# A change to a kernel

A Trainium2 kernel in Tile. Each change is traced through the code before it is run; then its result is given, and at the end why.

## The inputs

From the reference program:

~~~python
D_MODEL = 2048
BATCH = 1
SEQ = 512
DEPTH = 1
CTX_LEN = 256
GRID_W = 64
N_DIR = 2
MIX_WIDTH = D_MODEL
GLA_HEADS = 4
GLA_WIDTH = MIX_WIDTH // 2
GLA_DV = GLA_WIDTH // GLA_HEADS
GLA_DK = GLA_DV // 2
GLA_LR = 16
GLA_NORMALIZER = 16.0
MLSTM_HEADS = 4
MLSTM_WIDTH = MIX_WIDTH - GLA_WIDTH
MLSTM_DV = MLSTM_WIDTH // MLSTM_HEADS
MLSTM_DK = MLSTM_DV // 2
CHUNK = 64
D_FF = 128 * ((8 * D_MODEL // 3 + 127) // 128)
CONV_K = 3
EPS = 1e-6
PROJ_SIZES = (GLA_HEADS * GLA_DK, GLA_HEADS * GLA_DK, GLA_WIDTH, GLA_WIDTH, GLA_LR,
              MLSTM_HEADS * MLSTM_DK, MLSTM_HEADS * MLSTM_DK, MLSTM_WIDTH, MLSTM_WIDTH,
              N_DIR * 2 * MLSTM_HEADS)
PROJ_WIDTH = sum(PROJ_SIZES)
PROJ_SPLITS = tuple(int(s) for s in np.cumsum(PROJ_SIZES)[:-1])
kernel_name = 'hymba_gla_mlstm_convffn_prefix_block'
_drawn_inputs = setup_inputs
def setup_inputs(seed: int = 0) -> dict:
    key = jax.random.key(seed)
    ks = jax.random.split(key, 20)
    f32 = jnp.float32
    L = DEPTH
    def nrm(k, shape, s):
        return jax.random.normal(k, shape, f32) * s
    gate_base = jnp.array([0.0, 3.0], f32)[None, None, :, None]
    return {
        'x': nrm(ks[0], (BATCH, SEQ, D_MODEL), 1.0),
        'c': nrm(ks[1], (BATCH, D_MODEL), 1.0),
        'ctx': nrm(ks[2], (BATCH, CTX_LEN, D_MODEL), 1.0),
        'c_ctx': nrm(ks[3], (D_MODEL,), 1.0),
        'w_mod': nrm(ks[4], (L, D_MODEL, 6 * D_MODEL), D_MODEL ** -0.5),
        'b_mod': nrm(ks[5], (L, 6 * D_MODEL), 0.01),
        'g_norm1': 1.0 + nrm(ks[6], (L, D_MODEL), 0.05),
        'g_norm2': 1.0 + nrm(ks[7], (L, D_MODEL), 0.05),
        'w_in': nrm(ks[8], (L, D_MODEL, PROJ_WIDTH), D_MODEL ** -0.5),
        'gla_w_lr': nrm(ks[9], (L, N_DIR, GLA_LR, GLA_HEADS * GLA_DK), GLA_LR ** -0.5),
        'gla_b_lr': nrm(ks[10], (L, N_DIR, GLA_HEADS * GLA_DK), 0.1),
        'mlstm_b_gate': gate_base + nrm(ks[11], (L, N_DIR, 2, MLSTM_HEADS), 0.1),
        'gla_g_norm': 1.0 + nrm(ks[12], (L, GLA_DV), 0.05),
        'mlstm_g_norm': 1.0 + nrm(ks[13], (L, MLSTM_DV), 0.05),
        'w_out': nrm(ks[14], (L, MIX_WIDTH, D_MODEL), MIX_WIDTH ** -0.5),
        'w_up': nrm(ks[15], (L, D_MODEL, 2 * D_FF), D_MODEL ** -0.5),
        'conv_w': nrm(ks[16], (L, CONV_K, CONV_K, D_FF), 1.0 / CONV_K),
        'conv_b': nrm(ks[17], (L, D_FF), 0.01),
        'w_down': nrm(ks[18], (L, D_FF, D_MODEL), D_FF ** -0.5),
        'g_final': 1.0 + nrm(ks[19], (D_MODEL,), 0.05),
    }
def setup_inputs(seed=0):
    import zlib
    import numpy as np
    out = dict(_drawn_inputs(seed))
    spreads = {}
    factors = {'b_mod': 2.802,
     'gla_b_lr': 2.848,
     'gla_g_norm': 3.113,
     'mlstm_g_norm': 4.485,
     'conv_b': 21.515}
    for name, (base, spread) in spreads.items():
        noise = np.random.default_rng([zlib.crc32(name.encode()), seed]).standard_normal(out[name].shape)
        drawn = base * np.exp(spread * noise) if base else spread * noise
        out[name] = __import__('jax').numpy.asarray(drawn.astype(out[name].dtype))
    for name, factor in factors.items():
        out[name] = (out[name] * factor).astype(out[name].dtype)
    return out
~~~

## The kernel

This version passes the check below.

~~~python
from contextlib import ExitStack, nullcontext
import numpy as np
import concourse.bacc as bacc
import concourse.bass as bass
import concourse.tile as tile
from concourse import mybir
from concourse._compat import with_exitstack
from concourse.bass_utils import run_bass_kernel_spmd
F32 = mybir.dt.float32
F32R = mybir.dt.float32r
U8 = mybir.dt.uint8
AF = mybir.ActivationFunctionType
ALU = mybir.AluOpType
PSUM = bass.MemoryType.PSUM
P = 128
D = 2048
KT = D // P
KP = KT // 2
T = 512
TJ = T // P
TC = 256
CJ = TC // P
H = 4
DK = 128
DV = 256
ROWS, GW = 8, 64
FF = 5504
NF = FF // P
EPS = 1e-6
SCALE = DK ** -0.5
DECAY = 1.0 / 16.0
LEVELS = [1, 2, 4, 8, 16, 32, 64]
QUADS = [4] * 10 + [3]
GROUPS = [[0, 1], [2, 3], [4, 5], [6, 7], [8, 9, 10]]
GLA_COLS = {"q": 0, "k": 512, "v": 1024, "g": 2048, "lr": 3072}
ML_COLS = {"q": 3088, "k": 3600, "v": 4112, "g": 5136, "lr": 6160}
C_ID, C_LS, C_US, C_SEG = (P * i for i in range(4))
C_SA = C_SEG + T
C_ONE = C_SA + 32
C_END = C_ONE + 1
def constants():
    c = np.zeros((P, C_END), np.float32)
    i = np.arange(P)
    c[:, C_ID : C_ID + P] = np.eye(P)
    c[:, C_LS : C_LS + P] = i[:, None] > i[None, :]
    c[:, C_US : C_US + P] = i[:, None] < i[None, :]
    c[:, C_SEG : C_SEG + T] = np.arange(T) % P > 0
    c[:, C_SA : C_SA + 32] = i[:, None] % 32 == np.arange(32)[None, :]
    c[:, C_ONE] = 1.0
    return c
def masks():
    m = np.zeros((P, len(LEVELS), P), np.float32)
    a, z = np.arange(P)[:, None], np.arange(P)[None, :]
    for n, b in enumerate(LEVELS):
        m[:, n, :] = (a // (2 * b) == z // (2 * b)) & (a // b != z // b)
    return m
@with_exitstack
def block_kernel(ctx: ExitStack, tc: tile.TileContext, a: dict, out: bass.AP):
    nc = tc.nc
    V, S, G, PE = nc.vector, nc.scalar, nc.gpsimd, nc.tensor
    def pool(stack, name, bufs=1, space=None):
        if space is None:
            return stack.enter_context(tc.tile_pool(name=name, bufs=bufs))
        return stack.enter_context(tc.tile_pool(name=name, bufs=bufs, space=space))
    def sub(o, x, y):
        V.tensor_tensor(out=o, in0=x, in1=y, op=ALU.subtract)
    def mul(o, x, y):
        V.tensor_tensor(out=o, in0=x, in1=y, op=ALU.mult)
    def add(o, x, y):
        V.tensor_tensor(out=o, in0=x, in1=y, op=ALU.add)
    def split(hi, lo, x):
        S.copy(hi, x)
        sub(lo, x, hi.bitcast(F32))
    def mm3(o, ah, al, bh, bl, start, stop, **kw):
        PE.matmul(o, ah, bh, start=start, stop=False, **kw)
        PE.matmul(o, ah, bl, start=False, stop=False, **kw)
        PE.matmul(o, al, bh, start=False, stop=stop, **kw)
    keep = pool(ctx, "keep")
    cst = keep.tile([P, C_END], F32, name="cst")
    cols = keep.tile([P, 148], F32, name="cols")
    msk = keep.tile([P, len(LEVELS), P], U8, name="msk")
    csil = keep.tile([P, KT], F32, name="csil")
    modc = {n: keep.tile([P, KT], F32, name=f"mod{n}") for n in (2, 3, 4, 5)}
    wraw = pool(ctx, "wraw", 4)
    whi = pool(ctx, "whi", 2)
    wlo = pool(ctx, "wlo", 2)
    actp = pool(ctx, "actp")
    yp = pool(ctx, "yp")
    psA = pool(ctx, "psA", 6, PSUM)
    psB = pool(ctx, "psB", 2, PSUM)
    def cc(off, n=P, p=P):
        return cst[0:p, off : off + n]
    ident = cc(C_ID)
    ones = cst[:, C_ONE : C_ONE + 1].to_broadcast([P, P])
    gn1, gn2, gnf, gnh = cols[:, 0:16], cols[:, 16:32], cols[:, 128:144], cols[:, 144:148]
    bmod = cols[:, 32:128]
    def acc(name, shape=(P, T)):
        return psA.tile(list(shape), F32, name=name, tag="acc")
    def psb(name, shape=(P, T)):
        return psB.tile(list(shape), F32, name=name, tag="psb")
    def ytile(k, name, shape=(P, T)):
        return yp.tile(list(shape), F32, name=name, tag=f"y{k}")
    def acttile(k, part, name):
        return actp.tile([P, T], F32R, name=name, tag=f"a{part}{k}")
    def rsqrt(v, t, o):
        S.activation(t, v, AF.Ln)
        S.activation(o, t, AF.Exp, scale=-0.5)
        mul(t, o, o)
        mul(t, t, v)
        V.tensor_scalar(out=t, in0=t, scalar1=-0.5, scalar2=1.5, op0=ALU.mult, op1=ALU.add)
        mul(o, o, t)
    def mean_eps(v, ps, n):
        V.tensor_scalar(out=v, in0=ps, scalar1=1.0 / n, scalar2=EPS, op0=ALU.mult, op1=ALU.add)
    fillers = []
    loads = [0]
    def load_split(src, name, n=2, w=512):
        raw = wraw.tile([P, n, w], F32, name=f"raw_{name}", tag="raw")
        hi = whi.tile([P, n, w], F32R, name=f"hi_{name}", tag="hi")
        lo = wlo.tile([P, n, w], F32R, name=f"lo_{name}", tag="lo")
        nc.sync.dma_start(raw, src)
        with tc.high_priority():
            split(hi, lo, raw)
        loads[0] += 1
        for _ in range(1 + loads[0] % 2):
            if fillers:
                fillers.pop(0)()
        return hi, lo
    def unit(src, name, xh, xl, n=4):
        accs = [acc(f"{name}_{i}") for i in range(n)]
        for kp in range(KP):
            wh, wl = load_split(src[kp], f"{name}_{kp}", w=P * n)
            for i in range(n):
                for kk in range(2):
                    k = 2 * kp + kk
                    mm3(accs[i], wh[:, kk, P * i : P * i + P], wl[:, kk, P * i : P * i + P],
                        xh[k], xl[k], k == 0, k == KT - 1)
        return accs
    def mod_rows(region, n):
        name = f"m{region}_{n}"
        bank = psb(f"ps_{name}")
        ps, pc = bank[:, 0:256], bank[:, 256:260].rearrange("p (b c) -> p b c", c=2)
        for q in range(4):
            pl = mraw if q < 2 else wraw
            raw = pl.tile([P, 4, 256], F32, name=f"raw_{name}_{q}", tag="raw")
            nc.sync.dma_start(raw, a["w_mod1"][8 * region + n, q])
            for g in range(4):
                PE.matmul(ps[32 * g : 32 * g + 32, :], cact[:, 4 * q + g, :], raw[:, g, :],
                          start=(q == 0), stop=(q == 3), skip_group_check=True)
        rows = tmp.tile([P, 256], F32, name=f"rows_{name}", tag="rows")
        with tc.high_priority():
            S.copy(rows, ps)
        for b in range(2):
            ins = PE.matmul(pc[:, b, :], rows[:, P * b : P * b + P], cc(C_SA, 2), start=True, stop=True)
        return pc, ins.ins
    def mod_chunk(region, n, kp, parts):
        name = f"m{region}_{n}_{kp}"
        raw = wraw.tile([P, 2, T], F32, name=f"raw_{name}", tag="raw")
        nc.sync.dma_start(raw, a["w_mod2"][region - 2, n, kp])
        if kp == 0:
            parts += [accp.tile([P, T], F32, name=f"mp{i}_{name}", tag=f"mp{i}") for i in range(2)]
        dv, po = parts
        with tc.high_priority():
            c0, c1 = csil[:, 2 * kp : 2 * kp + 1], csil[:, 2 * kp + 1 : 2 * kp + 2]
            if kp == 0:
                V.tensor_scalar(out=dv, in0=raw[:, 0, :], scalar1=c0, scalar2=None, op0=ALU.mult)
                S.activation(po, raw[:, 1, :], AF.Copy, scale=c1)
            else:
                V.scalar_tensor_tensor(out=dv, in0=raw[:, 0, :], scalar=c0, in1=dv, op0=ALU.mult, op1=ALU.add)
                S.activation(raw[:, 1, :], raw[:, 1, :], AF.Copy, scale=c1)
                G.tensor_tensor(out=po, in0=po, in1=raw[:, 1, :], op=ALU.add)
        if kp < KP - 1:
            return
        ps = psb(f"mc{region}_{n}", (P, 4))
        for i in range(4):
            for part in parts:
                PE.matmul(ps[:, i : i + 1], part[:, P * i : P * i + P], cst[:, C_ONE : C_ONE + 1],
                          start=part is dv, stop=part is po)
        o = modc[region][:, 4 * n : 4 * n + 4]
        add(o, ps, bmod[:, 16 * region + 4 * n : 16 * region + 4 * n + 4])
        if region == 4:
            V.scalar_tensor_tensor(out=o, in0=o, scalar=1.0, in1=gn2[:, 4 * n : 4 * n + 4], op0=ALU.add, op1=ALU.mult)
    def mod_fillers():
        for region in (2, 3, 4, 5):
            for n in range(4):
                parts = []
                for kp in range(KP):
                    yield lambda r=region, n=n, kp=kp, p=parts: mod_chunk(r, n, kp, p)
    def project_chunk(kp, wh, wl, hx, hc, aq, ak, av, ac):
        ks = (2 * kp, 2 * kp + 1)
        for o, c0 in ((aq, 0), (ak, P)):
            for kk, k in enumerate(ks):
                mm3(o, wh[:, kk, c0 : c0 + P], wl[:, kk, c0 : c0 + P], hx[0][k], hx[1][k], k == 0, k == KT - 1)
        for j in range(TJ):
            for kk, k in enumerate(ks):
                js = slice(P * j, P * j + P)
                mm3(av[j // 2][:, j % 2, :], hx[0][k][:, js], hx[1][k][:, js], wh[:, kk, 256:], wl[:, kk, 256:],
                    k == 0 and j % 2 == 0, k == KT - 1, skip_group_check=True)
        for j in range(CJ):
            for kk, k in enumerate(ks):
                js = slice(P * j, P * j + P)
                mm3(ac[j], hc[0][k][:, js], hc[1][k][:, js], wh[:, kk, P:], wl[:, kk, P:], k == 0, k == KT - 1)
    def project(h, hx, hc, before=None):
        aq, ak = acc(f"aq{h}"), acc(f"ak{h}")
        av = [acc(f"av{h}_{b}", (P, 2, DV)) for b in range(2)]
        ac = [acc(f"ac{h}_{j}", (P, DK + DV)) for j in range(CJ)]
        for kp in range(KP):
            wh, wl = load_split(a["w_heads"][h, kp], f"h{h}_{kp}")
            after = before(kp) if before is not None else None
            with tc.issue_after(after) if after is not None else nullcontext():
                project_chunk(kp, wh, wl, hx, hc, aq, ak, av, ac)
        return aq, ak, av, ac
    st_h = ExitStack()
    hcp = pool(st_h, "hcp")
    states = pool(st_h, "states")
    glr = states.tile([48, T + TC], F32, name="glr")
    acol = states.tile([P, 2, CJ + TJ, H], F32, name="acol")
    thr = states.tile([P, 2, TJ, H], F32, name="thr")
    gccol = states.tile([P, 2, H], F32, name="gccol")
    wc = states.tile([P, 2, CJ, H], F32, name="wc")
    negg = states.tile([36, T], F32, name="negg")
    bg = states.tile([36, 2], F32, name="bg")
    hx = ([], [])
    hc = ([], [])
    st_0 = ExitStack()
    xp = pool(st_0, "xp")
    tmp = pool(st_0, "tmp0", 2)
    mraw = pool(st_0, "mraw", 4)
    wsm = xp.tile([P, KT, 32], F32, name="wsm")
    cact = xp.tile([P, KT, 32], F32, name="cact")
    cv = xp.tile([P, 32], F32, name="cv")
    ce = xp.tile([P, 32], F32, name="ce")
    bp1 = xp.tile([P, KT], F32, name="bp1")
    scol = xp.tile([P, KT, 2], F32, name="scol")
    shcol = xp.tile([P, KT, 2], F32, name="shcol")
    rstd = xp.tile([P, T + TC], F32, name="rstd")
    ssum = xp.tile([P, T + TC], F32, name="ssum")
    nc.sync.dma_start(cv, a["cvec"])
    xl, xc = [], []
    for k in range(KT):
        xl.append(ytile(k, f"xl{k}"))
        xc.append(actp.tile([P, TC], F32, name=f"xc{k}", tag=f"al{k}"))
        nc.sync.dma_start(xl[k], a["xT"][k])
        nc.sync.dma_start(xc[k], a["ctxT"][k])
    nc.sync.dma_start(cst, a["consts"])
    nc.sync.dma_start(cols, a["cols"])
    S.preload_act_table_set("natural_log_exp_and_others")
    S.activation(ce, cv, AF.Exp, scale=-1.0)
    V.tensor_scalar(out=ce, in0=ce, scalar1=1.0, scalar2=None, op0=ALU.add)
    V.reciprocal(out=ce, in_=ce)
    V.memset(cact, 0.0)
    mul(csil, cv[:, 0:16], ce[:, 0:16])
    V.tensor_copy(cact[:, :, 0], csil)
    mul(cact[:, :, 1], cv[:, 16:32], ce[:, 16:32])
    for k in range(KT):
        sq = ssum if k == 0 else tmp.tile([P, T + TC], F32, name=f"sq_{k}", tag="sq")
        S.activation(sq[:, 0:T], xl[k], AF.Square)
        S.activation(sq[:, T:], xc[k], AF.Square)
        if k:
            add(ssum, ssum, sq)
    ss_l, ss_c = psb("ss_l"), psb("ss_c", (P, TC))
    PE.matmul(ss_l, ones, ssum[:, 0:T], start=True, stop=True)
    PE.matmul(ss_c, ones, ssum[:, T:], start=True, stop=True)
    V.tensor_scalar(out=bp1, in0=bmod[:, 16:32], scalar1=1.0, scalar2=None, op0=ALU.add)
    var = tmp.tile([P, T + TC], F32, name="var1", tag="sq")
    scr = tmp.tile([P, T + TC], F32, name="scr1", tag="sq")
    mean_eps(var[:, 0:T], ss_l, D)
    mean_eps(var[:, T:], ss_c, D)
    rsqrt(var, scr, rstd)
    def modulate(n):
        for k in (2 * n, 2 * n + 1):
            mul(xc[k], xc[k], rstd[:, T:])
            mul(xl[k], xl[k], rstd[:, 0:T])
        for region, dst in ((1, scol), (0, shcol)):
            pc, ins = mod_rows(region, n)
            for b in range(2):
                k = 2 * n + b
                if region == 1:
                    V.tensor_scalar(out=dst[:, k, :], in0=pc[:, b, :], scalar1=bp1[:, k : k + 1],
                                    scalar2=gn1[:, k : k + 1], op0=ALU.add, op1=ALU.mult)
                else:
                    V.tensor_scalar(out=dst[:, k, :], in0=pc[:, b, :], scalar1=bmod[:, k : k + 1],
                                    scalar2=None, op0=ALU.add)
        for k in (2 * n, 2 * n + 1):
            V.tensor_scalar(out=xl[k], in0=xl[k], scalar1=scol[:, k, 0:1],
                            scalar2=shcol[:, k, 0:1], op0=ALU.mult, op1=ALU.add)
            V.tensor_scalar(out=xc[k], in0=xc[k], scalar1=scol[:, k, 1:2],
                            scalar2=shcol[:, k, 1:2], op0=ALU.mult, op1=ALU.add)
            hc[0].append(hcp.tile([P, TC], F32R, name=f"hch{k}"))
            hc[1].append(hcp.tile([P, TC], F32R, name=f"hcl{k}"))
            split(hc[0][k], hc[1][k], xc[k])
            hx[0].append(acttile(k, "h", f"hTh{k}"))
            hx[1].append(acttile(k, "l", f"hTl{k}"))
            split(hx[0][k], hx[1][k], xl[k])
        return ins
    modulate(0)
    first = project(0, hx, hc, before=lambda kp: modulate(kp + 1) if kp + 1 < KP else None)
    nc.sync.dma_start(wsm, a["w_small"])
    nc.sync.dma_start(bg, a["b_gate"])
    mskf = mraw.tile([P, len(LEVELS), P], F32, name="mskf", tag="raw")
    nc.sync.dma_start(mskf, a["masks"])
    V.tensor_copy(msk, mskf)
    V.memset(glr, 1.0)
    gm = tmp.tile([P, T + TC], F32, name="gm", tag="sq")
    for c0, n, hs in ((0, T, (xl,)), (T, TC, hc)):
        ps = psb(f"gm{c0}", (P, n))
        for k in range(KT):
            g = 32 * (k % 4)
            for part in hs:
                PE.matmul(ps[g : g + 32, :], wsm[:, k, :], part[k] if part is xl else part[k].bitcast(F32),
                          start=(k < 4 and part is hs[0]), stop=(k >= 12 and part is hs[-1]), skip_group_check=True)
        S.copy(gm[:, c0 : c0 + n], ps)
    for c0, n in ((0, T), (T, TC)):
        ps = psb(f"glr{c0}", (48, n))
        PE.matmul(ps[0:16, :], cc(C_SA, 16), gm[:, c0 : c0 + n], start=True, stop=True)
        PE.matmul(ps[32:48, :], cc(C_SA + 16, 16), gm[:, c0 : c0 + n], start=True, stop=True)
        V.tensor_copy(glr[0:16, c0 : c0 + n], ps[0:16, :])
        V.tensor_copy(glr[32:48, c0 : c0 + n], ps[32:48, :])
    st_0.close()
    accp = pool(st_h, "accp")
    st_2 = ExitStack()
    wk = pool(st_2, "work")
    wk2 = pool(st_2, "work2", 2)
    def wtile(name, tag, *shape):
        return wk.tile([P, *shape], F32, name=name, tag=tag)
    def evict(h, accs):
        ml = h >= H
        aq, ak, av, ac = accs
        qk = wtile(f"qk{h}", "qk", 2, T)
        v = wtile(f"v{h}", "v", TJ, DV + 2)
        kn = wtile(f"kn{h}", "kn", CJ, DK)
        vn = wtile(f"vn{h}", "vn", CJ, DV + 2)
        if ml:
            V.memset(v[:, :, DV:], 1.0)
            V.memset(vn[:, :, DV:], 1.0)
        with tc.high_priority():
            S.activation(qk[:, 0, :], aq, AF.Copy, scale=1.0 if ml else SCALE)
            S.activation(qk[:, 1, :], ak, AF.Copy, scale=SCALE if ml else 1.0)
            V.tensor_copy(v[:, 0:2, 0:DV], av[0])
            S.copy(v[:, 2:4, 0:DV], av[1])
            for j in range(CJ):
                S.activation(kn[:, j, :], ac[j][:, 0:DK], AF.Copy, scale=SCALE if ml else 1.0)
                V.tensor_copy(vn[:, j, 0:DV], ac[j][:, DK:])
        return qk, v, kn, vn
    def log_sigmoid(o, ps, t):
        S.activation(t, ps, AF.Abs)
        S.activation(t, t, AF.Exp, scale=-1.0)
        S.activation(t, t, AF.Ln, bias=1.0)
        V.scalar_tensor_tensor(out=o, in0=ps, scalar=0.0, in1=t, op0=ALU.min, op1=ALU.subtract)
    def finish(h, ob, ssq, yT):
        var = wtile(f"var{h}", "st1", TJ)
        scr = wtile(f"scr{h}", "st2", TJ)
        r = wtile(f"rs{h}", "st3", TJ)
        mean_eps(var, ssq, DV)
        rsqrt(var, scr, r)
        for j in range(TJ):
            V.tensor_scalar(out=ob[:, j, :], in0=ob[:, j, :], scalar1=r[:, j : j + 1], scalar2=None, op0=ALU.mult)
        for b in range(2):
            ps = psb(f"yt{h}_{b}")
            for j in range(TJ):
                PE.transpose(ps[:, P * j : P * j + P], ob[:, j, P * b : P * b + P], ident)
            g = 2 * (h // H) + b
            yT.append(ytile(2 * h + b, f"yT{2 * h + b}"))
            S.activation(yT[-1], ps, AF.Copy, scale=gnh[:, g : g + 1])
    def gla(h, qk, v, kn, vn, yT):
        wlr = wk.tile([17, 2, DK], F32, name=f"wlr{h}", tag="wlr")
        nc.sync.dma_start(wlr, a["w_lr"][h])
        cla = ytile(13, f"cla{h}", (P, 2, CJ, DK))
        ct = ytile(15, f"ct{h}", (P, 2, CJ, DK))
        for d in range(2):
            ps = psb(f"cdec{h}{d}", (P, CJ, DK))
            for j in range(CJ):
                PE.matmul(ps[:, j, :], glr[0:17, T + P * j : T + P * j + P], wlr[:, d, :], start=True, stop=True)
            log_sigmoid(cla[:, d], ps, ct[:, d])
        ps = psb(f"csum{h}", (P, 2, CJ, DK))
        for d in range(2):
            tri = cc(C_LS) if d == 0 else cc(C_US)
            for j in range(CJ):
                more = j == d
                PE.matmul(ps[:, d, j, :], tri, cla[:, d, j, :], start=True, stop=not more)
                if more:
                    PE.matmul(ps[:, d, j, :], ones, cla[:, d, 1 - j, :], start=False, stop=True)
        kd = ytile(14, f"kd{h}", (P, 2, CJ, DK))
        S.activation(kd, ps, AF.Exp, scale=DECAY)
        for d in range(2):
            mul(kd[:, d], kd[:, d], kn)
        ps = psb(f"cst{h}", (P, 2, DV))
        for d in range(2):
            for j in range(CJ):
                PE.matmul(ps[:, d, :], kd[:, d, j, :], vn[:, j, 0:DV], start=(j == 0), stop=(j == CJ - 1))
        s0 = wtile(f"s0{h}", "state", 2, DV + 2)
        S.copy(s0[:, :, 0:DV], ps)
        la = wtile(f"la{h}", "la", 2, T)
        t = wtile(f"lt{h}", "tmp", 2, T)
        bt = [ytile(8 + d, f"bt{h}{d}") for d in range(2)]
        b2 = [ytile(10 + d, f"b2{h}{d}") for d in range(2)]
        seg = cc(C_SEG, T)
        for d in range(2):
            ps = psb(f"dec{h}{d}")
            PE.matmul(ps, wlr[:, d, :], glr[0:17, 0:T], start=True, stop=True)
            log_sigmoid(la[:, d], ps, t[:, d])
            o, x = bt[d], la[:, d]
            if d == 1:
                o, x = o[:, ::-1], x[:, ::-1]
            V.tensor_tensor_scan(out=o, data0=seg, data1=x, initial=0.0, op0=ALU.mult, op1=ALU.add)
        for d in range(2):
            order = list(range(TJ)) if d == 0 else list(range(TJ - 1, -1, -1))
            j = order[0]
            V.tensor_copy(b2[d][:, P * j : P * j + P], bt[d][:, P * j : P * j + P])
            for p, j in zip(order, order[1:]):
                e = P * p + P - 1 if d == 0 else P * p
                V.tensor_scalar(out=b2[d][:, P * j : P * j + P], in0=bt[d][:, P * j : P * j + P],
                                scalar1=b2[d][:, e : e + 1], scalar2=None, op0=ALU.add)
        sc = wtile(f"sc{h}", "la", 2, TJ, P)
        scd, sc1 = sc[:, 0], sc[:, 1]
        sc2 = [ytile(12 + i, f"sc2{h}{i}", (P, 2, 2 * P)) for i in range(2)]
        ps = psb(f"sd{h}", (P, TJ, P))
        for j in range(TJ):
            PE.matmul(ps[:, j, :], qk[:, 1, P * j : P * j + P], qk[:, 0, P * j : P * j + P], start=True, stop=True)
        V.scalar_tensor_tensor(out=scd, in0=ps, scalar=2.0, in1=ident.unsqueeze(1).to_broadcast([P, TJ, P]),
                               op0=ALU.mult, op1=ALU.mult)
        for lv, b in enumerate(LEVELS + [P, 2 * P]):
            src = bt if b < P else b2
            ex = wk2.tile([P, 2, T], F32, name=f"ex{h}_{lv}", tag="ex")
            e4 = ex.rearrange("p s (n a b) -> p s n a b", a=2, b=b)
            sf = src[0].rearrange("p (n a b) -> p n a b", a=2, b=b)
            sb = src[1].rearrange("p (n a b) -> p n a b", a=2, b=b)
            n = T // (2 * b)
            rf = sf[:, :, 0, b - 1 : b].to_broadcast([P, n, b])
            rb = sb[:, :, 1, 0:1].to_broadcast([P, n, b])
            G.tensor_tensor(out=e4[:, 0, :, 1, :], in0=sf[:, :, 1, :], in1=rf, op=ALU.subtract)
            G.tensor_tensor(out=e4[:, 0, :, 0, :], in0=sb[:, :, 0, :], in1=rb, op=ALU.subtract)
            sub(e4[:, 1, :, 0, :], rf, sf[:, :, 0, :])
            sub(e4[:, 1, :, 1, :], rb, sb[:, :, 1, :])
            S.activation(ex, ex, AF.Exp, scale=DECAY)
            mul(ex, ex, qk)
            if b <= P:
                ps = psb(f"sl{h}_{lv}", (P, TJ, P))
                for i in range(TJ):
                    j = i if b < P else i ^ 1
                    PE.matmul(ps[:, i, :], ex[:, 1, P * i : P * i + P], ex[:, 0, P * j : P * j + P],
                              start=True, stop=True)
                if b < P:
                    V.copy_predicated(scd, msk[:, lv, :].unsqueeze(1).to_broadcast([P, TJ, P]), ps)
                else:
                    S.copy(sc1, ps)
            else:
                for half in range(2):
                    ps = psb(f"sl{h}_{lv}_{half}", (P, 2, 2 * P))
                    for ii in range(2):
                        i = 2 * half + ii
                        j0 = 2 * P * (1 - half)
                        PE.matmul(ps[:, ii, :], ex[:, 1, P * i : P * i + P], ex[:, 0, j0 : j0 + 2 * P],
                                  start=True, stop=True)
                    S.copy(sc2[half], ps)
        qi = wtile(f"qi{h}", "tmp", 2, T)
        for d in range(2):
            S.activation(qi[:, d, :], b2[d], AF.Exp, scale=DECAY)
        mul(qi, qi, qk[:, 0:1, :].to_broadcast([P, 2, T]))
        ssq = wtile(f"ssq{h}", "ssq", TJ)
        junk = wtile(f"junk{h}", "kn", DV)
        ob = wk2.tile([P, TJ, DV], F32, name=f"ob{h}", tag="ex")
        for j in range(TJ):
            po = psb(f"po{h}_{j}", (P, DV))
            js = slice(P * j, P * j + P)
            j2 = P * (j % 2)
            parts = [(qi[:, d, js], s0[:, d, 0:DV]) for d in range(2)]
            parts += [(scd[:, j, :], v[:, j, 0:DV]), (sc1[:, j ^ 1, :], v[:, j ^ 1, 0:DV])]
            far = 1 if j < 2 else 0
            parts += [(sc2[far][:, i, j2 : j2 + P], v[:, 2 * far + i, 0:DV]) for i in range(2)]
            for n, (l, r) in enumerate(parts):
                PE.matmul(po, l, r, start=(n == 0), stop=(n == len(parts) - 1))
            S.activation(junk, po, AF.Square, accum_out=ssq[:, j : j + 1])
            V.tensor_copy(ob[:, j, :], po)
        finish(h, ob, ssq, yT)
    def ml_gates():
        W = T + TC
        rows = [slice(32 * d, 32 * d + H) for d in range(2)]
        lat0, ctx0 = (TC, 0), (0, T)
        li = wk2.tile([36, W], F32, name="li", tag="ex")
        pf = wk2.tile([36, W], F32, name="pf", tag="ex")
        ab = wk.tile([36, W], F32, name="ab", tag="tmp")
        cum = wk.tile([36, W], F32, name="cum", tag="la")
        G.memset(li, 0.0)
        G.memset(pf, 0.0)
        G.memset(cum, 0.0)
        for t, r in ((0, li), (1, pf)):
            for c0, n, at in ((0, T, lat0), (T, TC, ctx0)):
                ps = psb(f"pre{t}{c0}", (36, n))
                for d in range(2):
                    e = C_ID + 32 + 8 * d + 4 * t
                    PE.matmul(ps[rows[d], :], cst[32:48, e : e + H], glr[32:48, c0 : c0 + n], start=True, stop=True)
                for d in range(2):
                    V.tensor_scalar(out=r[rows[d], at[d] : at[d] + n], in0=ps[rows[d], :],
                                    scalar1=bg[rows[d], t : t + 1], scalar2=None, op0=ALU.add)
        log_sigmoid(pf, pf, ab)
        for d in range(2):
            o, x = cum[rows[d], :], pf[rows[d], :]
            if d == 1:
                o, x = o[:, ::-1], x[:, ::-1]
            V.tensor_tensor_scan(out=o, data0=x, data1=x, initial=0.0, op0=ALU.add, op1=ALU.bypass)
        sub(li, li, cum)
        gmx = pf
        for d in range(2):
            o, x = gmx[rows[d], :], li[rows[d], :]
            if d == 1:
                o, x = o[:, ::-1], x[:, ::-1]
            V.tensor_tensor_scan(out=o, data0=x, data1=x, initial=0.0, op0=ALU.max, op1=ALU.bypass)
        add(cum, cum, gmx)
        dg = wk.tile([36, H], F32, name="dg", tag="st1")
        for d in range(2):
            pa = psb(f"pa{d}", (P, CJ + 2 * TJ, H))
            e = cst[rows[d], C_ID + 32 * d : C_ID + 32 * d + H]
            for j in range(CJ + TJ):
                s = ctx0[d] + P * j if j < CJ else lat0[d] + P * (j - CJ)
                PE.transpose(pa[:, j, :], li[rows[d], s : s + P], e)
            for j in range(TJ):
                s = lat0[d] + P * j
                PE.transpose(pa[:, CJ + TJ + j, :], cum[rows[d], s : s + P], e)
            S.copy(acol[:, d], pa[:, 0 : CJ + TJ, :])
            S.activation(thr[:, d], pa[:, CJ + TJ :, :], AF.Exp, scale=-1.0)
            end = TC - 1 if d == 0 else T
            V.tensor_scalar(out=negg[rows[d], :], in0=gmx[rows[d], lat0[d] : lat0[d] + T], scalar1=-1.0,
                            scalar2=None, op0=ALU.mult)
            V.tensor_scalar(out=dg[rows[d], :], in0=e, scalar1=gmx[rows[d], end : end + 1], scalar2=None, op0=ALU.mult)
            pg = psb(f"pgc{d}", (P, H))
            PE.matmul(pg, cst[rows[d], C_ONE : C_ONE + 1].to_broadcast([H, P]), dg[rows[d], :], start=True, stop=True)
            V.tensor_copy(gccol[:, d, :], pg)
        for d in range(2):
            for j in range(CJ):
                sub(wc[:, d, j, :], acol[:, d, j, :], gccol[:, d, :])
        S.activation(wc, wc, AF.Exp)
    def mlstm(h, qk, v, kn, vn, yT):
        hh = h - H
        q, k = qk[:, 0, :], qk[:, 1, :]
        kt = ytile(15, f"kt{h}", (P, 2, CJ, DK))
        for d in range(2):
            for j in range(CJ):
                V.tensor_scalar(out=kt[:, d, j, :], in0=kn[:, j, :], scalar1=wc[:, d, j, hh : hh + 1],
                                scalar2=None, op0=ALU.mult)
        c0 = wtile(f"c0{h}", "state", 2, DV + 2)
        for d in range(2):
            ps = psb(f"cst{h}{d}", (P, DV + 2))
            for j in range(CJ):
                PE.matmul(ps, kt[:, d, j, :], vn[:, j, :], start=(j == 0), stop=(j == CJ - 1))
            S.copy(c0[:, d, :], ps)
        qs = wtile(f"qs{h}", "tmp", 2, T)
        pd = []
        for d in range(2):
            rows = slice(32 * d, 32 * d + H)
            pg = psb(f"pg{h}{d}")
            PE.matmul(pg, cst[rows, C_ID + 32 * d + hh : C_ID + 32 * d + hh + 1].to_broadcast([H, P]), negg[rows, :],
                      start=True, stop=True)
            S.activation(qs[:, d, :], pg, AF.Exp, bias=gccol[:, d, hh : hh + 1])
            mul(qs[:, d, :], qs[:, d, :], q)
            ed = wk2.tile([P, 10 * P], F32, name=f"ed{h}{d}", tag="ex")
            at = 0
            spans = []
            for i in range(TJ):
                j0, j1 = (P * i, T) if d == 0 else (0, P * i + P)
                e = ed[:, at : at + j1 - j0]
                spans.append((e, j0, j1))
                at += j1 - j0
                S.activation(e, pg[:, j0:j1], AF.Exp, bias=acol[:, d, CJ + i, hh : hh + 1])
                blk = e[:, P * i - j0 : P * i - j0 + P]
                s = 1 if d == 0 else -1
                G.affine_select(out=blk, in_=blk, compare_op=ALU.is_ge, fill=0.0, base=0,
                                pattern=[[s, P]], channel_multiplier=-s)
            pd.append(spans)
        for i in range(TJ):
            ps = psb(f"s{h}{i}")
            PE.matmul(ps, k[:, P * i : P * i + P], q, start=True, stop=True)
            for d in range(2):
                e, j0, j1 = pd[d][i]
                mul(e, e, ps[:, j0:j1])
        ssq = wtile(f"ssq{h}", "ssq", TJ)
        junk = wtile(f"junk{h}", "kn", DV)
        ob = wtile(f"ob{h}", "la", TJ, DV)
        for j in range(TJ):
            for d in range(2):
                po = psb(f"po{h}_{j}{d}", (P, DV + 2))
                js = slice(P * j, P * j + P)
                PE.matmul(po, qs[:, d, js], c0[:, d, :], start=True, stop=False)
                rng = range(j + 1) if d == 0 else range(j, TJ)
                for i in rng:
                    e, j0, _ = pd[d][i]
                    PE.matmul(po, e[:, P * j - j0 : P * j - j0 + P], v[:, i, :], start=False, stop=(i == rng[-1]))
                dn = wtile(f"dn{h}_{j}{d}", f"dn{d}", 1)
                V.tensor_scalar(out=dn, in0=po[:, DV : DV + 1], scalar1=-1.0, scalar2=thr[:, d, j, hh : hh + 1],
                                op0=ALU.mult, op1=ALU.max)
                V.tensor_tensor(out=dn, in0=po[:, DV : DV + 1], in1=dn, op=ALU.max)
                V.reciprocal(out=dn, in_=dn)
                if d == 0:
                    S.activation(ob[:, j, :], po[:, 0:DV], AF.Copy, scale=dn)
                else:
                    V.scalar_tensor_tensor(out=ob[:, j, :], in0=po[:, 0:DV], scalar=dn, in1=ob[:, j, :],
                                           op0=ALU.mult, op1=ALU.add)
            S.activation(junk, ob[:, j, :], AF.Square, accum_out=ssq[:, j : j + 1])
        finish(h, ob, ssq, yT)
    yT = []
    for h in range(2 * H):
        accs = first if h == 0 else project(h, hx, hc)
        tiles = evict(h, accs)
        if h == H:
            ml_gates()
            fillers += list(mod_fillers())
        (mlstm if h >= H else gla)(h, *tiles, yT)
    st_2.close()
    st_3 = ExitStack()
    gp = pool(st_3, "gp", 2)
    rp = pool(st_3, "rp")
    for g in range(4):
        accs = unit(a["w_gates"][g], f"ga{g}", *hx)
        for i in range(4):
            k = 4 * g + i
            sg = gp.tile([P, T], F32, name=f"sg{k}", tag="sg")
            with tc.high_priority():
                S.activation(sg, accs[i], AF.Silu if g < 2 else AF.Sigmoid)
                mul(yT[k], yT[k], sg)
    tc.keep_in_program_order(S.preload_act_table_set("natural_log_exp_and_others"))
    yh, yl, x2 = [], [], []
    for k in range(KT):
        yh.append(acttile(k, "h", f"yTh{k}"))
        yl.append(acttile(k, "l", f"yTl{k}"))
        split(yh[k], yl[k], yT[k])
        x2.append(ytile(k, f"x2_{k}"))
        nc.sync.dma_start(x2[k], a["xT"][k])
    ssum = rp.tile([P, T], F32, name="ssum")
    def residual(accs, blk, gate, sums, sqp, tag="sq"):
        for i, ps in enumerate(accs):
            k = 4 * blk + i
            V.scalar_tensor_tensor(out=x2[k], in0=ps, scalar=gate[:, k : k + 1], in1=x2[k], op0=ALU.mult, op1=ALU.add)
            if sums is not None:
                sq = sums if k == 0 else sqp.tile([P, T], F32, name=f"sqr{blk}_{k}_{tag}", tag=tag)
                S.activation(sq, x2[k], AF.Square)
                if k:
                    add(sums, sums, sq)
    def token_rstd(sums, pl, name, tags=("rs1", "rs2", "rs3")):
        ps = psb(f"ps_{name}")
        PE.matmul(ps, ones, sums, start=True, stop=True)
        var, scr, o = (pl.tile([P, T], F32, name=f"rs{n}_{name}", tag=t) for n, t in enumerate(tags))
        mean_eps(var, ps, D)
        rsqrt(var, scr, o)
        return o
    for n in range(4):
        accs = unit(a["w_out"][n], f"wo{n}", yh, yl)
        with tc.high_priority():
            residual(accs, n, modc[2], ssum, gp)
    with tc.high_priority():
        r2 = token_rstd(ssum, rp, "rms2")
    assert not fillers
    h2 = ([], [])
    with tc.high_priority():
        for k in range(KT):
            t = gp.tile([P, T], F32, name=f"h2_{k}", tag="h2")
            mul(t, x2[k], r2)
            V.tensor_scalar(out=t, in0=t, scalar1=modc[4][:, k : k + 1], scalar2=modc[3][:, k : k + 1],
                            op0=ALU.mult, op1=ALU.add)
            h2[0].append(acttile(k, "h", f"h2h{k}"))
            h2[1].append(acttile(k, "l", f"h2l{k}"))
            split(h2[0][k], h2[1][k], t)
    st_3.close()
    st_h.close()
    fp = pool(ctx, "fp")
    tp = pool(ctx, "tp", 4)
    cwt = fp.tile([P, NF, 9], F32, name="cwt")
    cbt = fp.tile([P, NF], F32, name="cbt")
    nc.sync.dma_start(cwt, a["conv_w"])
    nc.sync.dma_start(cbt, a["conv_b"])
    pads = [fp.tile([P, ROWS + 2, GW + 2], F32, name=f"pad{i}") for i in range(4)]
    for p in pads:
        G.memset(p, 0.0)
    gs = {}
    def up_gate(q):
        accs = unit(a["w_up4"][2 * q] if q < 10 else a["w_up3"][0], f"ug{q}", *h2, n=QUADS[q])
        convs = []
        for i, ps in enumerate(accs):
            f = 4 * q + i
            with tc.high_priority():
                S.copy(pads[i][:, 1 : ROWS + 1, 1 : GW + 1], ps.rearrange("p (r c) -> p r c", c=GW))
            t = tp.tile([P, T], F32, name=f"cv{f}", tag="cv")
            t3 = t.rearrange("p (r c) -> p r c", c=GW)
            for tap in range(9):
                src = pads[i][:, tap // 3 : tap // 3 + ROWS, tap % 3 : tap % 3 + GW]
                w = cwt[:, f, tap : tap + 1]
                if tap == 0:
                    S.activation(t3, src, AF.Identity, scale=w, bias=cbt[:, f : f + 1])
                else:
                    V.scalar_tensor_tensor(out=t3, in0=src, scalar=w, in1=t3, op0=ALU.mult, op1=ALU.add)
            S.activation(t, t, AF.Silu)
            convs.append(t)
        return convs
    def up_val(q, convs):
        accs = unit(a["w_up4"][2 * q + 1] if q < 10 else a["w_up3"][1], f"uv{q}", *h2, n=QUADS[q])
        for i, ps in enumerate(accs):
            f = 4 * q + i
            with tc.high_priority():
                mul(convs[i], convs[i], ps)
                gh = fp.tile([P, T], F32R, name=f"gh{f}", tag=f"gh{f % 8 if q < 10 else 8 + i}")
                gl = fp.tile([P, T], F32R, name=f"gl{f}", tag=f"gl{f % 8 if q < 10 else 8 + i}")
                split(gh, gl, convs[i])
            gs[f] = (gh, gl)
    last = GROUPS[-1]
    def down(qs):
        fs = [f for q in qs for f in range(4 * q, 4 * q + QUADS[q])]
        for blk in range(4):
            accs = [acc(f"dn{fs[0]}_{blk}_{i}") for i in range(4)]
            for p in range(0, len(fs), 2):
                pair = fs[p : p + 2]
                wh, wl = load_split(a["w_down"][blk][:, pair[0] : pair[0] + len(pair), :],
                                    f"d{pair[0]}_{blk}", n=len(pair))
                for i in range(4):
                    for ff, f in enumerate(pair):
                        mm3(accs[i], wh[:, ff, P * i : P * i + P], wl[:, ff, P * i : P * i + P],
                            gs[f][0], gs[f][1], f == fs[0], f == fs[-1])
            with tc.high_priority():
                residual(accs, blk, modc[5], fsum if qs == last else None, tp, "cv")
    fsum = fp.tile([P, T], F32, name="fsum")
    todo = list(GROUPS)
    for q in range(len(QUADS)):
        convs = up_gate(q)
        if len(todo) > 1 and q > todo[0][-1]:
            down(todo.pop(0))
        up_val(q, convs)
    down(todo.pop(0))
    r3 = token_rstd(fsum, tp, "rmsf", ("cv",) * 3)
    for k in range(KT):
        if k % 3 == 2:
            S.activation(x2[k], x2[k], AF.Copy, scale=gnf[:, k : k + 1])
            G.tensor_tensor(out=x2[k], in0=x2[k], in1=r3, op=ALU.mult)
        else:
            V.scalar_tensor_tensor(out=x2[k], in0=x2[k], scalar=gnf[:, k : k + 1], in1=r3, op0=ALU.mult, op1=ALU.mult)
        nc.sync.dma_start(out[k], x2[k])
def arrange(x, c, ctx, c_ctx, w_mod, b_mod, g_norm1, g_norm2, w_in, gla_w_lr, gla_b_lr, mlstm_b_gate,
            gla_g_norm, mlstm_g_norm, w_out, w_up, conv_w, conv_b, w_down, g_final):
    def col(v):
        return v.reshape(-1, P).T
    def blocks(w, n):
        return w.reshape(-1, 2, P, n).transpose(0, 2, 1, 3)
    w_in, w_out, w_up, w_down = w_in[0], w_out[0], w_up[0], w_down[0]
    r = {}
    r["consts"] = constants()
    r["masks"] = masks()
    r["cols"] = np.concatenate([col(g_norm1[0]), col(g_norm2[0]), col(b_mod[0]), col(g_final), col(gla_g_norm[0]),
                                col(mlstm_g_norm[0])], 1)
    r["cvec"] = np.concatenate([col(c[0]), col(c_ctx)], 1)
    r["xT"] = x[0].T.reshape(KT, P, T)
    r["ctxT"] = ctx[0].T.reshape(KT, P, TC)
    r["w_mod1"] = w_mod[0][:, : 2 * D].reshape(4, 4, P, 16, 256).transpose(3, 0, 2, 1, 4)
    r["w_mod2"] = w_mod[0][:, 2 * D :].reshape(KP, 2, P, 4, 4, 512).transpose(3, 4, 0, 2, 1, 5)
    small = np.concatenate([w_in[:, GLA_COLS["lr"] : GLA_COLS["lr"] + 16], w_in[:, ML_COLS["lr"] : ML_COLS["lr"] + 16]], 1)
    r["w_small"] = small.reshape(KT, P, 32).transpose(1, 0, 2)
    heads = []
    for cols in (GLA_COLS, ML_COLS):
        for h in range(H):
            w = np.concatenate([w_in[:, cols[n] + s * h : cols[n] + s * h + s]
                                for n, s in (("q", DK), ("k", DK), ("v", DV))], 1)
            heads.append(blocks(w, 512))
    r["w_heads"] = np.stack(heads)
    gates = np.concatenate([w_in[:, cols["g"] : cols["g"] + 1024] for cols in (GLA_COLS, ML_COLS)], 1)
    r["w_gates"] = np.stack([blocks(gates[:, 512 * g : 512 * g + 512], 512) for g in range(4)])
    lr = np.concatenate([gla_w_lr[0], gla_b_lr[0][:, None, :]], 1)
    r["w_lr"] = lr.reshape(2, 17, H, DK).transpose(2, 1, 0, 3)
    bg = np.zeros((36, 2), np.float32)
    for d in range(2):
        bg[32 * d : 32 * d + H] = mlstm_b_gate[0, d].T
    r["b_gate"] = bg
    r["w_out"] = np.stack([blocks(w_out[:, 512 * n : 512 * n + 512], 512) for n in range(4)])
    r["w_up4"] = np.stack([blocks(w_up[:, FF * s + 512 * q : FF * s + 512 * q + 512], 512)
                           for q in range(10) for s in range(2)])
    r["w_up3"] = np.stack([blocks(w_up[:, FF * s + 5120 : FF * s + 5504], 384) for s in range(2)])
    r["w_down"] = w_down.reshape(NF, P, 4, 512).transpose(2, 1, 0, 3)
    r["conv_w"] = conv_w[0].reshape(9, NF, P).transpose(2, 1, 0)
    r["conv_b"] = col(conv_b[0])
    return {k: np.ascontiguousarray(v) for k, v in r.items()}
def build(nc, arrays):
    ins = {k: nc.dram_tensor(f"in_{k}", v.shape, mybir.dt.from_np(v.dtype), kind="ExternalInput").ap()
           for k, v in arrays.items()}
    out = nc.dram_tensor("out_0", (KT, P, T), F32, kind="ExternalOutput").ap()
    with tile.TileContext(nc) as tc:
        block_kernel(tc, ins, out)
def kernel(**inputs):
    arrays = arrange(**{k: np.asarray(v) for k, v in inputs.items()})
    nc = bacc.Bacc("TRN2", target_bir_lowering=False, num_devices=1)
    build(nc, arrays)
    r = run_bass_kernel_spmd(nc, [{f"in_{k}": v for k, v in arrays.items()}], core_ids=[0])
    return r.results[0]["out_0"].reshape(D, T).T.reshape(1, T, D)
~~~

## The check

Each version is built for the chip and then run in the instruction-level simulator with its race detector on. The run must end, and the outputs must be finite and agree with the reference within bounds. A version can fail by a data race, a semaphore race, a deadlock, NaN or inf, wrong values, a read of memory that it has not written, or a refusal by the build. The simulator fills memory that was never written with NaN and refuses most reads of bytes that still belong to an earlier tile. Tile gives a tile its slot at its first write; tiles of one tag take their slots in the order in which the code first writes them, while other ready work may be reordered; a deadlock over slots is found when the kernel is built. The race detector takes semaphore waits and drains, with what follows from them, as order. Queue order serves between TensorE's matmuls and transposes, except in the row-tile case below; on another engine it does not order a compute instruction's write after an earlier compute instruction's read, whatever the distance. It also counts as data races, when nothing orders them, two engines on one PSUM bank and 32-partition quadrant, reads included; two matmuls from different row tiles of one tiling mode into one bank and quadrant; and two Pool instructions in which different Q7 cores both read or both write the same 16 partitions, the cores being counted from each operand's start partition. A wait on an engine's compute instruction covers its earlier compute instructions. Most reads of SBUF or PSUM bytes last written under another tensor's name are refused, padding included.

## Change 1, to the kernel above

~~~diff
--- before.py
+++ after.py
@@ -170,11 +170,10 @@
                 G.tensor_tensor(out=po, in0=po, in1=raw[:, 1, :], op=ALU.add)
         if kp < KP - 1:
             return
+        G.tensor_tensor(out=po, in0=po, in1=dv, op=ALU.add)
         ps = psb(f"mc{region}_{n}", (P, 4))
         for i in range(4):
-            for part in parts:
-                PE.matmul(ps[:, i : i + 1], part[:, P * i : P * i + P], cst[:, C_ONE : C_ONE + 1],
-                          start=part is dv, stop=part is po)
+            PE.matmul(ps[:, i : i + 1], po[:, P * i : P * i + P], cst[:, C_ONE : C_ONE + 1], start=True, stop=True)
         o = modc[region][:, 4 * n : 4 * n + 4]
         add(o, ps, bmod[:, 16 * region + 4 * n : 16 * region + 4 * n + 4])
         if region == 4:
@@ -624,40 +623,53 @@
         split(yh[k], yl[k], yT[k])
         x2.append(ytile(k, f"x2_{k}"))
         nc.sync.dma_start(x2[k], a["xT"][k])
-    ssum = rp.tile([P, T], F32, name="ssum")
-    def residual(accs, blk, gate, sums, sqp, tag="sq"):
-        for i, ps in enumerate(accs):
-            k = 4 * blk + i
-            V.scalar_tensor_tensor(out=x2[k], in0=ps, scalar=gate[:, k : k + 1], in1=x2[k], op0=ALU.mult, op1=ALU.add)
-            if sums is not None:
-                sq = sums if k == 0 else sqp.tile([P, T], F32, name=f"sqr{blk}_{k}_{tag}", tag=tag)
-                S.activation(sq, x2[k], AF.Square)
-                if k:
-                    add(sums, sums, sq)
-    def token_rstd(sums, pl, name, tags=("rs1", "rs2", "rs3")):
-        ps = psb(f"ps_{name}")
-        PE.matmul(ps, ones, sums, start=True, stop=True)
-        var, scr, o = (pl.tile([P, T], F32, name=f"rs{n}_{name}", tag=t) for n, t in enumerate(tags))
+    def residual(k, ps, gate, sl=slice(0, T)):
+        xx = x2[k][:, sl]
+        V.scalar_tensor_tensor(out=xx, in0=ps, scalar=gate[:, k : k + 1], in1=xx, op0=ALU.mult, op1=ALU.add)
+    def square(k, sums, pl, tag, sl=slice(0, T)):
+        n = sl.stop - sl.start
+        first = not sums
+        sq = pl.tile([P, n], F32, name=f"sq{tag}{k}_{sl.start}", tag="sums" if first else tag)
+        S.activation(sq, x2[k][:, sl], AF.Square)
+        if first or k >= KT - 2:
+            sums.append(sq)
+        else:
+            add(sums[0], sums[0], sq)
+    def token_rstd(sums, pl, name, n=T):
+        nj = n // P
+        ps = psb(f"ps_{name}", (P, nj))
+        for j in range(nj):
+            for i, sq in enumerate(sums):
+                PE.matmul(ps[:, j : j + 1], sq[:, P * j : P * j + P], cst[:, C_ONE : C_ONE + 1],
+                          start=(i == 0), stop=(i == len(sums) - 1))
+        var, scr, r = (pl.tile([P, nj], F32, name=f"{t}_{name}", tag=t) for t in ("rs1", "rs2", "rs3"))
         mean_eps(var, ps, D)
-        rsqrt(var, scr, o)
+        rsqrt(var, scr, r)
+        o = psb(f"rb_{name}", (P, n))
+        for j in range(nj):
+            PE.matmul(o[:, P * j : P * j + P], r[:, j : j + 1].to_broadcast([P, P]), ident, start=True, stop=True)
         return o
+    sums2 = []
     for n in range(4):
         accs = unit(a["w_out"][n], f"wo{n}", yh, yl)
         with tc.high_priority():
-            residual(accs, n, modc[2], ssum, gp)
+            for i in range(4):
+                residual(4 * n + i, accs[i], modc[2])
+                square(4 * n + i, sums2, gp, "sq")
     with tc.high_priority():
-        r2 = token_rstd(ssum, rp, "rms2")
+        r2 = token_rstd(sums2, rp, "rms2")
     assert not fillers
     h2 = ([], [])
     with tc.high_priority():
         for k in range(KT):
             t = gp.tile([P, T], F32, name=f"h2_{k}", tag="h2")
-            mul(t, x2[k], r2)
-            V.tensor_scalar(out=t, in0=t, scalar1=modc[4][:, k : k + 1], scalar2=modc[3][:, k : k + 1],
-                            op0=ALU.mult, op1=ALU.add)
+            sk, bk = modc[4][:, k : k + 1], modc[3][:, k : k + 1]
             h2[0].append(acttile(k, "h", f"h2h{k}"))
             h2[1].append(acttile(k, "l", f"h2l{k}"))
-            split(h2[0][k], h2[1][k], t)
+            mul(t, x2[k], r2)
+            S.activation(h2[0][k], t, AF.Identity, scale=sk, bias=bk)
+            V.tensor_scalar(out=t, in0=t, scalar1=sk, scalar2=bk, op0=ALU.mult, op1=ALU.add)
+            sub(h2[1][k], t, h2[0][k].bitcast(F32))
     st_3.close()
     st_h.close()
     fp = pool(ctx, "fp")
@@ -699,37 +711,74 @@
                 gl = fp.tile([P, T], F32R, name=f"gl{f}", tag=f"gl{f % 8 if q < 10 else 8 + i}")
                 split(gh, gl, convs[i])
             gs[f] = (gh, gl)
-    last = GROUPS[-1]
-    def down(qs):
-        fs = [f for q in qs for f in range(4 * q, 4 * q + QUADS[q])]
-        for blk in range(4):
-            accs = [acc(f"dn{fs[0]}_{blk}_{i}") for i in range(4)]
-            for p in range(0, len(fs), 2):
-                pair = fs[p : p + 2]
-                wh, wl = load_split(a["w_down"][blk][:, pair[0] : pair[0] + len(pair), :],
-                                    f"d{pair[0]}_{blk}", n=len(pair))
-                for i in range(4):
-                    for ff, f in enumerate(pair):
-                        mm3(accs[i], wh[:, ff, P * i : P * i + P], wl[:, ff, P * i : P * i + P],
-                            gs[f][0], gs[f][1], f == fs[0], f == fs[-1])
-            with tc.high_priority():
-                residual(accs, blk, modc[5], fsum if qs == last else None, tp, "cv")
-    fsum = fp.tile([P, T], F32, name="fsum")
+    def fspan(qs):
+        return [f for q in qs for f in range(4 * q, 4 * q + QUADS[q])]
+    def down_block(fs, blk):
+        accs = [acc(f"dn{fs[0]}_{blk}_{i}") for i in range(4)]
+        for p in range(0, len(fs), 2):
+            pair = fs[p : p + 2]
+            wh, wl = load_split(a["w_down"][blk][:, pair[0] : pair[0] + len(pair), :], f"d{pair[0]}_{blk}", n=len(pair))
+            for i in range(4):
+                for ff, f in enumerate(pair):
+                    mm3(accs[i], wh[:, ff, P * i : P * i + P], wl[:, ff, P * i : P * i + P],
+                        gs[f][0], gs[f][1], f == fs[0], f == fs[-1])
+        with tc.high_priority():
+            for i in range(4):
+                residual(4 * blk + i, accs[i], modc[5])
     todo = list(GROUPS)
     for q in range(len(QUADS)):
         convs = up_gate(q)
         if len(todo) > 1 and q > todo[0][-1]:
-            down(todo.pop(0))
+            for blk in range(4):
+                down_block(fspan(todo[0]), blk)
+            todo.pop(0)
         up_val(q, convs)
-    down(todo.pop(0))
-    r3 = token_rstd(fsum, tp, "rmsf", ("cv",) * 3)
-    for k in range(KT):
-        if k % 3 == 2:
+    tc.keep_in_program_order(S.preload_act_table_set("natural_log_exp_and_others"))
+    fs = fspan(todo[0])
+    halves = [slice(0, T // 2), slice(T // 2, T)]
+    sums3 = [[], []]
+    for blk in range(3):
+        down_block(fs, blk)
+        for k in range(4 * blk, 4 * blk + 4):
+            for hf, sl in enumerate(halves):
+                square(k, sums3[hf], fp, f"fq{hf}", sl)
             S.activation(x2[k], x2[k], AF.Copy, scale=gnf[:, k : k + 1])
-            G.tensor_tensor(out=x2[k], in0=x2[k], in1=r3, op=ALU.mult)
-        else:
-            V.scalar_tensor_tensor(out=x2[k], in0=x2[k], scalar=gnf[:, k : k + 1], in1=r3, op0=ALU.mult, op1=ALU.mult)
-        nc.sync.dma_start(out[k], x2[k])
+    wd = []
+    for n, f in enumerate(fs):
+        raw = wraw.tile([P, T], F32, name=f"raw_dl{f}", tag="raw")
+        wh, wl = acttile(n, "h", f"dlh{f}"), acttile(n, "l", f"dll{f}")
+        nc.sync.dma_start(raw, a["w_down"][3][:, f, :])
+        with tc.high_priority():
+            split(wh, wl, raw)
+        wd.append((wh, wl))
+    for hf, sl in enumerate(halves):
+        accs = [acc(f"dl{hf}_{i}", (P, 2, T // 2)) for i in range(2)]
+        order = [(n, i) for n in range(len(fs)) for i in range(4)]
+        if hf == 1:
+            order = [(n, i) for i in range(4) for n in range(len(fs))]
+        for n, i in order:
+            gh, gl = gs[fs[n]]
+            mm3(accs[i // 2][:, i % 2, :], wd[n][0][:, P * i : P * i + P], wd[n][1][:, P * i : P * i + P],
+                gh[:, sl], gl[:, sl], n == 0 and i % 2 == 0, n == len(fs) - 1, skip_group_check=True)
+        with tc.high_priority():
+            for i in range(4):
+                residual(12 + i, accs[i // 2][:, i % 2, :], modc[5], sl)
+                square(12 + i, sums3[hf], fp, f"fq{hf}", sl)
+            r3 = token_rstd(sums3[hf], fp, f"rmsf{hf}", T // 2)
+            r3s = fp.tile([P, T // 2], F32, name=f"r3s{hf}", tag=f"r3s{hf}")
+            S.copy(r3s, r3)
+            for k in range(0, KT, 2):
+                o = actp.tile([P, 2, T // 2], F32, name=f"o{hf}_{k}", tag=f"a{'hl'[hf]}{11 + k // 4}" if k % 4 else f"a{'lh'[hf]}{11 + k // 4}")
+                for i in range(2):
+                    xx = x2[k + i][:, sl]
+                    if k + i >= 12:
+                        V.scalar_tensor_tensor(out=o[:, i, :], in0=xx, scalar=gnf[:, k + i : k + i + 1], in1=r3,
+                                               op0=ALU.mult, op1=ALU.mult)
+                    elif k in (2, 6, 10):
+                        G.tensor_tensor(out=o[:, i, :], in0=xx, in1=r3s, op=ALU.mult)
+                    else:
+                        mul(o[:, i, :], xx, r3)
+                nc.sync.dma_start(out[k : k + 2, :, sl].rearrange("k p t -> p k t"), o)
 def arrange(x, c, ctx, c_ctx, w_mod, b_mod, g_norm1, g_norm2, w_in, gla_w_lr, gla_b_lr, mlstm_b_gate,
             gla_g_norm, mlstm_g_norm, w_out, w_up, conv_w, conv_b, w_down, g_final):
     def col(v):
~~~

### Trace

1. The diff, hunk by hunk.
 - `mod_chunk`: a Pool add `po += dv`, then one matmul per column instead of two.
 - `residual` is split into `residual` (x2 slice) and `square` (tags "sums" and a passed tag, in a passed pool). `token_rstd` now forms a (P, nj) column statistic and broadcasts it into a psB bank.
 - The `w_out` loop uses `sums2` in `gp`. The h2 block has ScalarE write hi and VectorE compute lo.
 - The down path: `down_block`, `fspan`, a table preload, blocks 0 to 2 with squares in `fp` under tags "sums", "fq0", "fq1", and x2 scaled in place.
 - Block 3: `wd` in actp tags ah0..10 and al0..10, two halves of T, two psA banks per half, `r3s`, `o` in actp tags 11..14, and output DMAs of [P, 2, 256].

2. `mod_chunk`. `G.tensor_tensor(out=po, in0=po, in1=dv)` has only SBUF operands, so it is legal on Pool. dv is written by VectorE at kp 0..7 and po by ScalarE then Pool; Tile orders these. Pool reads and writes the same lanes from partition 0. The column sum of po + dv equals the old two-matmul accumulation. Each column has start and stop true, so clearing the bank's bits loses no data. This closes.

3. `token_rstd` arithmetic, n=512. nj = 4. Column j gets sq[:, 128j:128j+128].T @ ones, summed over the three list entries. Groups run one after another in one bank, so each start clears only bits of finished columns. The broadcast: lhsT is r[:, j] repeated over 128 columns, rhs is ident, so out[m, n] = r[n]. This is the token's rstd on every partition. VectorE then reads one PSUM operand and one SBUF operand, which is legal.

4. How many squares are alive for rms2? `first` is true for k=0 only, which takes "sums". For k=1..13 a "sq" tile is added and released. k=14 and k=15 are appended, so both stay alive until the matmuls. The pool is `gp = pool(st_3, "gp", 2)`, tag "sq" has two slots, and both fit. psB holds ps and then o, two slots of two. This closes.

5. h2. ScalarE reads t and writes h2[0][k] in F32R as sk*t+bk. VectorE then overwrites t with the same affine, a write after ScalarE's read that Tile guards, and `sub` forms lo from that t. A last-bit difference between the engines ends up in lo. The ah/al tags were held by yTh/yTl, last read in `unit(w_out)`, so the slots are free. This closes.

6. The loop over q. Groups pop at q=2, 4, 6, 8, leaving [8, 9, 10]. `fspan` gives f=32..42, eleven entries, with gh tags 0..7 and 8..10 distinct. The last pair in `down_block` has length 1. This closes.

7. `square` for the last norm: the call is `square(k, sums3[hf], fp, f"fq{hf}", sl)`. The pool is `fp = pool(ctx, "fp")`, whose default is bufs=1. Is tag "sums" asked for twice? At k=0, hf=0 writes sq in "sums", then hf=1 writes a second tile with the same tag. The second must wait until the first has been read for the last time, by hf 0's `token_rstd` matmuls. Does hf 0's chain need anything from hf 1? Its squares use "fq0", and its residuals use x2[12..15] and accs dl0; neither touches sums3[1]. The scaling of x2[0] waits on hf 1's square, but it is needed only by o, after r3. So this one delays work without itself closing a cycle.

8. Tag "fq0", one slot. Trips k=1..13: written, added to sums[0], released. At k=14, `if first or k >= KT - 2: sums.append(sq)` is taken, so sqfq014 keeps the only slot. At k=15 `pl.tile([P, n], ..., tag=tag)` asks for "fq0" again. Its first write, `S.activation(sq, x2[15][:, 0:256], AF.Square)`, needs sqfq014 released.

9. Who releases sqfq014? Its readers are in `token_rstd` with nj = 2 and sums = [sum, sq14, sq15]. The matmuls in code order are: j=0: sum, sq14, sq15; j=1: sum, sq14, sq15. The last read of sq14 is at j=1, i=1, after the j=0, i=2 matmul that reads sq15. So sq15's write waits for the j=1 read of sq14; that matmul stands behind the j=0 read of sq15; that read needs sq15's write. This is a cycle.

10. Could the scheduler lift the j=1 matmuls over the j=0, i=2 one? All six write the same psB tile in one bank, and TensorE writes to a bank keep queue order. Were they lifted, j=1's start would clear the bank's bits, as the Trainium skill's PSUM page states for a first matmul, and the later j=0 matmul would overwrite the partial sum. The code as written needs both squares at once. The contrast with step 4 is the pool: `gp` has two slots, `fp` has one. hf=1 with "fq1" repeats the same demand.

11. Remaining places. dl banks: [P, 2, 256] is one 2 KiB bank; start only at n=0 and even i, and the odd column block finds clear bits and overwrites. For hf=1 the order is i-major, with i=0 first in each bank, so the start precedes i=1. `o` tags 11..14 do not meet wd tags 0..10; for each index, four k-pairs spread over h and l. r3s is copied to SBUF by ScalarE before Pool reads it, so Pool never touches PSUM. Ln and Exp lie in the preloaded set. Growth in fp is a few KiB, with fsum removed.

12. Weighing: everything except the one-slot tags of the last norm closes. The "fq0" demand for two live tiles from one slot occurs on every schedule that keeps the PE order, and slot cycles are found at build. The forecast is a deadlock over slots, with small doubt about how the scheduler treats the two column groups.

Verdict before the run: it deadlocks (chance of passing: 4 in 100).

### Result

The version deadlocked.

~~~text
DeadlockException: Deadlock detected!
Tile sqfq10_256_17779 (needed by I-17780, InstActivation from kernel.py::633) is waiting for a slot of tag 'sums' of pool 'fp' (bufs=1); all of that tag's slots are held by sqfq00_0_17777.
Tile sqfq12_256_17792 (needed by I-17793, InstActivation from kernel.py::633) is waiting for a slot of tag 'fq1' of pool 'fp' (bufs=1); all of that tag's slots are held by sqfq11_256_17785.
Tile sqfq015_0_18423 (needed by I-18424, InstActivation from kernel.py::633) is waiting for a slot of tag 'fq0' of pool 'fp' (bufs=1); all of that tag's slots are held by sqfq014_0_18420.
If the tiles on a line above must be live at the same time, raise bufs= for their tag or give some of them another tag.
  line 833, in kernel: build(nc, arrays)
  line 828, in build: with tile.TileContext(nc) as tc:
~~~

## Trying a fix

Steps 8 and 9 found it: sqfq015_0 needs the only fq0 slot, held by sqfq014_0; fq1 would repeat this. The sums line is step 7's: sqfq10_256 waits behind sqfq00_0, and sqfq12_256 behind sqfq11_256. The repair needs two square tags per half and a sum tag for each.

~~~diff
--- before.py
+++ after.py
@@ -630,5 +630,5 @@
         n = sl.stop - sl.start
         first = not sums
-        sq = pl.tile([P, n], F32, name=f"sq{tag}{k}_{sl.start}", tag="sums" if first else tag)
+        sq = pl.tile([P, n], F32, name=f"sq{tag}{k}_{sl.start}", tag=f"sums{sl.start}" if first else tag)
         S.activation(sq, x2[k][:, sl], AF.Square)
         if first or k >= KT - 2:
@@ -742,5 +742,5 @@
         for k in range(4 * blk, 4 * blk + 4):
             for hf, sl in enumerate(halves):
-                square(k, sums3[hf], fp, f"fq{hf}", sl)
+                square(k, sums3[hf], fp, f"fq{hf}{k % 2}", sl)
             S.activation(x2[k], x2[k], AF.Copy, scale=gnf[:, k : k + 1])
     wd = []
@@ -764,5 +764,5 @@
             for i in range(4):
                 residual(12 + i, accs[i // 2][:, i % 2, :], modc[5], sl)
-                square(12 + i, sums3[hf], fp, f"fq{hf}", sl)
+                square(12 + i, sums3[hf], fp, f"fq{hf}{i % 2}", sl)
             r3 = token_rstd(sums3[hf], fp, f"rmsf{hf}", T // 2)
             r3s = fp.tile([P, T // 2], F32, name=f"r3s{hf}", tag=f"r3s{hf}")
~~~

Squares 14 and 15 of a half now lie in different tags, each freed earlier by the adds of squares 12 and 13, so the column matmuls find both. The two running sums no longer share a slot. The patch adds three tiles of 1 KiB to fp; a count over the open pools gives about 206 KiB per partition, below roughly 208 KiB. That margin, and a fault hidden behind the deadlock, are the remaining risks. Chance of passing: 88 in 100.

The patched version passed the check.

The pass confirms that the slots were the fault and that no second one hid behind it; the patched version was not run on a chip. The patch cures the fault and adds no order, at the price of three more 1 KiB slots in `fp`. "The repair needs two square tags per half and a sum tag for each" goes too far: the code shows no cycle over the shared "sums" slot alone, and no run tested that hunk by itself. Two slots on the square tags would also serve.

## Why change 1 failed

A tile that a later reader still needs keeps its slot, so a tag needs as many slots as it has tiles live at one time. The rule is in the message; the read order is in `token_rstd`. Before the change, the first square went into `ssum` or `fsum`, and every later square was added to it at once. No matmul needed two squares together.

On a chip. The build stops while the instructions are being ordered, so no program exists and nothing reaches a chip.

The trace in hindsight. The forecast was right. Steps 8 and 9 decided it, and they hold.

Step 11 is false in "four k-pairs spread over h and l": each index serves two k-pairs per half (0 and 2 share 11), hence four tiles over both halves; h and l each get one per half. Its "with i=0 first in each bank" holds for the first bank only; the second begins with i=2, whose start precedes i=3, so the conclusion stands.

The result confirms the `fq0` wait of step 8. Step 7 found the "sums" wait and judged it a delay. The message lists it without showing whether it closes a cycle alone, and the code shows none. The patched version splits that tag as well, so its pass does not test the point. Step 10's repeat for "fq1", at k=14 and k=15, was not reached: the build stopped with `sqfq12_256` waiting. Step 12's doubt about the scheduler is settled.

To carry over. When a change keeps tiles in a list for later matmuls instead of adding them at once, count the tiles of each tag alive together against the bufs of the pool passed at each call. One helper fitted in a two-slot pool here and deadlocked in a one-slot pool.
